# A change to a kernel

A Trainium2 kernel in raw Bass. Each change is traced through the code before it is run; then its result is given, and at the end why.

## The inputs

From the reference program:

~~~python
D_MODEL = 1024
BATCH = 1
SEQ = 256
DEPTH = 2
GRID_W = 64
CTX_LEN = 256
CHUNK = 64
GLA_HEADS = 4
GLA_DK = 64
GLA_DV = 128
GLA_GATE_RANK = 16
GLA_GATE_TAU = 16.0
ATT_Q_HEADS = 8
ATT_KV_HEADS = 2
ATT_HEAD_DIM = 64
ATT_GROUP = ATT_Q_HEADS // ATT_KV_HEADS
ROPE_AXIS_DIM = ATT_HEAD_DIM // 2
ROPE_THETA = 10000.0
Q_BLOCK = 128
HGRN_HEADS = 8
HGRN_DF = 128
HGRN_DV = D_MODEL // HGRN_HEADS
D_FF = ((8 * D_MODEL + 3 * 256 - 1) // (3 * 256)) * 256
EVEN_SIZES = (GLA_HEADS * GLA_DK, GLA_HEADS * GLA_DK, GLA_HEADS * GLA_DV, GLA_HEADS * GLA_DV, 2 * GLA_GATE_RANK,
              ATT_Q_HEADS * ATT_HEAD_DIM, ATT_KV_HEADS * ATT_HEAD_DIM, ATT_KV_HEADS * ATT_HEAD_DIM)
ODD_SIZES = (HGRN_HEADS * HGRN_DF,) * 3 + (HGRN_HEADS * HGRN_DV,) * 2
EVEN_MIX = GLA_HEADS * GLA_DV + ATT_Q_HEADS * ATT_HEAD_DIM
ODD_MIX = HGRN_HEADS * HGRN_DV
N_HEADS = 16
N_KV_HEADS = 4
HEAD_DIM = D_MODEL // N_HEADS
GROUP = N_HEADS // N_KV_HEADS
ROT_DIM = HEAD_DIM // 4
TOP_K = 2
def setup_inputs(seed=0):
    out = dict(first_inputs(seed))
    for name, value in second_inputs(seed + 1).items():
        if name != "x":
            out[name + "_2"] = value
    return out
def setup_inputs(seed=0):
    import zlib
    import numpy as np
    out = dict(_drawn_inputs(seed))
    spreads = {}
    factors = {'gla_b_gate': 4.051,
     'gla_out_norm': 10.73,
     'att_q_norm': 8.0,
     'att_k_norm': 8.0,
     'hgrn_lower_bounds': 7.287,
     'hgrn_out_norm': 14.629,
     'sinks_2': 8.0,
     'norm_post_mix': 3.277,
     'norm_pre_ffn': 2.768,
     'norm_post_ffn': 3.286}
    for name, (base, spread) in spreads.items():
        noise = np.random.default_rng([zlib.crc32(name.encode()), seed]).standard_normal(out[name].shape)
        drawn = base * np.exp(spread * noise) if base else spread * noise
        out[name] = jnp.asarray(drawn.astype(out[name].dtype))
    for name, factor in factors.items():
        out[name] = (out[name] * factor).astype(out[name].dtype)
    return out
~~~

## The kernel

This version passes the check below. Parts that the changes do not touch are left out, as marked.

~~~python
from contextlib import ExitStack
import numpy as np
import concourse.bass as bass
from concourse import mybir
F32 = mybir.dt.float32
I32 = mybir.dt.int32
U32 = mybir.dt.uint32
ALU = mybir.AluOpType
ACT = mybir.ActivationFunctionType
AX = mybir.AxisListType
P = 128
D = 1024
KD = D // P
# ... lines 14 to 19 left out
EPS_RMS = 1e-6
EPS_LN = 1e-5
LEVELS = (64, 32, 16, 8, 4, 2, 1)
NL = 1 + len(LEVELS)
# ... lines 24 to 39 left out
def constants():
# ... lines 41 to 55 left out
    for d in range(2):
        sums = np.zeros((NL, P, P), np.float32)
        masks = np.zeros((NL, P, P), np.float32)
        sums[0] = (t <= x) if d == 0 else (t >= x)
        for n, h in enumerate(LEVELS):
            mid = x // (2 * h) * (2 * h) + h
            upper = x >= mid
            if d == 0:
                sums[n + 1] = np.where(upper, (t >= mid) & (t <= x), (t > x) & (t < mid))
            else:
                sums[n + 1] = np.where(upper, (t >= mid) & (t < x), (t >= x) & (t < mid))
# ... lines 67 to 70 left out
        c[:, C_SUM + d * NL * P:C_SUM + (d + 1) * NL * P] = sums.transpose(1, 0, 2).reshape(P, -1)
# ... lines 72 to 88 left out
        self.handle, self.owner, self.base = handle, owner, START
    def at(self, n):
        return self.base + n
    def passed(self, n):
        self.base += n
class Chain:
    def __init__(self, handle):
        self.handle, self.n = handle, 0
# ... lines 97 to 107 left out
def program(nc, a, out):
# ... lines 109 to 113 left out
    def sb(cx, name, shape, dt=F32):
        return cx.enter_context(nc.sbuf_tensor(unique(name), shape, dt))
    def pb(cx, name, shape, dt=F32):
# ... lines 117 to 127 left out
    act_chain, dve_chain, pool_chain = Chain(sem("act_chain")), Chain(sem("dve_chain")), Chain(sem("pool_chain"))
# ... lines 129 to 131 left out
    X = sb(root, "X", [P, 4, D])
# ... lines 133 to 144 left out
    link_v = lambda ins: dve_chain.link(nc.vector, ins)
    link_g = lambda ins: pool_chain.link(nc.gpsimd, ins)
# ... lines 147 to 169 left out
    def slot_view(j, rows, width):
        return ring_buf[:, ring.slot(j), 0:rows * width].rearrange("p (k n) -> p k n", k=rows)
    def stream(sp, j, src, turn=0):
        rows, width = src.shape[1], src.shape[2]
        sp.wait_ge(ring_free[ring.slot(j)].handle, START + ring.round(j) + turn)
        sp.dma_start(slot_view(j, rows, width), src).then_inc(ring_loaded[ring.slot(j)], 16)
    def await_item(pe, j, turn=0):
        pe.wait_ge(ring_loaded[ring.slot(j)], 16 * (ring.round(j) + 1) + 16 * turn)
    def free_item(j):
        nc.tensor.drain().then_inc(ring_free[ring.slot(j)].handle, 1)
    def by_rows(w):
        return w.rearrange("(k p) n -> p k n", p=P)
    s_norm = {n: signal(n, o) for n, o in (
        ("norm_sums", "scalar"), ("norm_rstd", "gpsimd"), ("norm_scaled", "vector"), ("norm_psum", "tensor"),
        ("norm_out_v", "vector"), ("norm_out_a", "scalar"))}
    s_tr = {n: signal(n, o) for n, o in (
        ("turn_psum", "tensor"), ("turn_taken", "scalar"))}
    def turn(src, tiles, parts=KD):
        with ExitStack() as cx:
            ps = [pb(cx, f"ps_turn{i}", [P, KD, P]) for i in range(2)]
            S = s_tr
            @block.tensor
            def _(pe):
                for i, t in enumerate(tiles):
                    pe.wait_ge(S["turn_taken"].handle, S["turn_taken"].at(i - 1))
                    for k in range(parts):
                        mm = nc.tensor.transpose(ps[i % 2][:, k, :], src(t, k), ident)
                    mm.then_inc(S["turn_psum"].handle, 1)
            @block.scalar
            def _(act):
                for i, t in enumerate(tiles):
                    act.wait_ge(S["turn_psum"].handle, S["turn_psum"].at(i + 1))
                    nc.scalar.activation(hT[:, 0:parts, t * P:(t + 1) * P], ps[i % 2][:, 0:parts, :], ACT.Copy)\
                        .then_inc(S["turn_taken"].handle, 1)
            for s in S.values():
                s.passed(len(tiles))
            meet()
    s_lin = {n: signal(n, o) for n, o in (
        ("lin_psum", "tensor"), ("lin_taken_a", "scalar"), ("lin_taken_v", "vector"))}
    def linear(w, tiles, take, cuts, parts=KD):
        with ExitStack() as cx:
            ps = [pb(cx, f"ps_lin{i}", [P, 512]) for i in range(4)]
            S = s_lin
            groups = [(j, t, lo + o, min(lo + o + step, hi), o) for j, (lo, hi, step) in enumerate(cuts)
                      for t in tiles for o in range(0, hi - lo, step)]
            @block.sync
            def _(sp):
                for j, (lo, hi, step) in enumerate(cuts):
                    stream(sp, j, by_rows(w)[:, :, lo:hi])
            @block.tensor
            def _(pe):
                for n, (j, t, lo, hi, o) in enumerate(groups):
                    if n == 0 or groups[n - 1][0] != j:
                        await_item(pe, j)
                    reader = S["lin_taken_a"] if n % 2 == 0 else S["lin_taken_v"]
                    pe.wait_ge(reader.handle, reader.at(n // 2 - 1))
                    view = slot_view(j, parts, cuts[j][1] - cuts[j][0])
                    for k in range(parts):
                        mm = nc.tensor.matmul(ps[n % 4][:, 0:hi - lo], hT[:, k, t * P:(t + 1) * P],
                                              view[:, k, o:o + hi - lo], start=k == 0, stop=k == parts - 1)
                    mm.then_inc(S["lin_psum"].handle, 1)
                    if n + 1 == len(groups) or groups[n + 1][0] != j:
                        free_item(j)
            @block.scalar
            def _(act):
                for n, (j, t, lo, hi, o) in enumerate(groups):
                    if n % 2 == 0:
                        act.wait_ge(S["lin_psum"].handle, S["lin_psum"].at(n + 1))
                        take(nc.scalar, t, lo, hi, ps[n % 4][:, 0:hi - lo]).then_inc(S["lin_taken_a"].handle, 1)
            @block.vector
            def _(dve):
                for n, (j, t, lo, hi, o) in enumerate(groups):
                    if n % 2 == 1:
                        dve.wait_ge(S["lin_psum"].handle, S["lin_psum"].at(n + 1))
                        take(nc.vector, t, lo, hi, ps[n % 4][:, 0:hi - lo]).then_inc(S["lin_taken_v"].handle, 1)
            S["lin_psum"].passed(len(groups))
            S["lin_taken_a"].passed((len(groups) + 1) // 2)
            S["lin_taken_v"].passed(len(groups) // 2)
            ring.pos += len(cuts)
            meet()
    def copy_on(eng, dst, src):
        return nc.scalar.activation(dst, src, ACT.Copy) if eng is nc.scalar else nc.vector.tensor_copy(dst, src)
    s_post = {n: signal(n, o) for n, o in (
        ("post_sums", "scalar"), ("post_added", "vector"), ("post_gate", "tensor"), ("post_gate_taken", "scalar"),
        ("post_rstd", "gpsimd"), ("ln_var", "vector"))}
    class GatedSeam:
        def __init__(self, cx, layer, site, following, tiles):
            self.layer, self.site, self.following, self.tiles = layer, site, following, tiles
# ... lines 258 to 264 stand in the diff
        def pe_begin(self, pe):
            for w in sorted(set(self.which)):
                for h in range(2):
                    at = 32 * (h if self.site == 0 else 2 + h)
                    mm = nc.tensor.matmul(self.gates[w][:, h * 512:(h + 1) * 512], sel(w, 2, at),
                                          mod_lines[at:at + 2, self.layer, self.site, :], start=True, stop=True)
            mm.then_inc(s_post["post_gate"].handle, 1)
        def act_begin(self, act):
            act.wait_ge(s_post["post_gate"].handle, s_post["post_gate"].at(1))
            for w in sorted(set(self.which)):
                last = nc.scalar.activation(self.rows[:, w, :], self.gates[w], ACT.Copy, scale=D ** 0.5)
            last.then_inc(s_post["post_gate_taken"].handle, 1)
        def pool_begin(self, pool):
            pass
        def dve_begin(self, dve):
            pass
        def act_room(self, act):
            pass
        def pe_room(self, pe, i):
            if i == 0:
                pe.wait_ge(s_post["post_gate_taken"].handle, s_post["post_gate_taken"].at(1))
        def act_first(self, act, i):
            self.y_done(act, i)
# ... lines 288 to 294 stand in the diff
            t, w = self.tiles[i], self.which[i]
# ... lines 296 to 306 stand in the diff
                r = self.rstd[:, 0, i:i + 1]
# ... lines 308 to 340 stand in the diff
            t, w, half = self.tiles[i], self.which[i], KD // 2
            act.wait_ge(s_norm["norm_psum"].handle, s_norm["norm_psum"].at(i + 1))
            if self.following is None:
                last = nc.scalar.activation(hT[:, 0:half, t * P:(t + 1) * P], self.turned[i % 2][:, 0:half, :], ACT.Copy)
            else:
                layer, site = self.following
                for k in range(half):
                    last = nc.scalar.activation(hT[:, k, t * P:(t + 1) * P], self.turned[i % 2][:, k, :], ACT.Identity,
                                                bias=mod_shift[:, layer, site, k, w:w + 1],
                                                scale=mod_gain[:, layer, site, k, w:w + 1])
            last.then_inc(s_norm["norm_out_a"].handle, 1)
        def dve_out(self, dve, i):
            t, w, half = self.tiles[i], self.which[i], KD // 2
            dve.wait_ge(s_norm["norm_psum"].handle, s_norm["norm_psum"].at(i + 1))
            if self.following is None:
                last = nc.vector.tensor_copy(hT[:, half:KD, t * P:(t + 1) * P], self.turned[i % 2][:, half:KD, :])
            else:
                layer, site = self.following
                for k in range(half, KD):
                    last = nc.vector.tensor_scalar(hT[:, k, t * P:(t + 1) * P], self.turned[i % 2][:, k, :],
                                                   mod_gain[:, layer, site, k, w:w + 1],
                                                   mod_shift[:, layer, site, k, w:w + 1], ALU.mult, ALU.add)
            last.then_inc(s_norm["norm_out_v"].handle, 1)
        def dve_end(self, dve):
            pass
# ... lines 366 to 374 stand in the diff
        nt = len(tiles)
        with ExitStack() as cx:
            if begun is None:
                ps_y = [pb(cx, f"ps_project{i}", [P, D]) for i in range(2)]
                turned = [pb(cx, f"ps_turned{i}", [P, KD, P]) for i in range(2)]
            else:
                ps_y = [begun[:, 2 * i:2 * i + 2, :].rearrange("p h n -> p (h n)") for i in range(2)]
                turned = [begun[:, 4 + 2 * i:6 + 2 * i, :].rearrange("p h (k n) -> p (h k) n", n=P) for i in range(2)]
            k_first = 0 if begun is None else KD - 1
            S = s_lin
            def y_done(eng, i):
                eng.wait_ge(S["lin_psum"].handle, S["lin_psum"].at(i + 1))
            gates = [x[:, :, :].rearrange("p k n -> p (k n)") for x in turned] if begun is None else \
                [begun[:, 4 + 2 * i:6 + 2 * i, :].rearrange("p h n -> p (h n)") for i in range(2)]
            seam.attach(gates, turned, lambda i: ps_y[i % 2][:, :], lambda i: Y[:, tiles[i], :], y_done)
            if begun is None:
                @block.sync
                def _(sp):
                    for h in range(2):
                        stream(sp, h, by_rows(w)[:, :, h * 512:(h + 1) * 512])
            @block.gpsimd
            def _(pool):
                seam.pool_begin(pool)
                seam.pool_steps(pool)
            @block.tensor
            def _(pe):
# ... lines 401 to 407 stand in the diff
                        view = slot_view(h, KD, 512)
                        for k in range(k_first, KD):
                            mm = nc.tensor.matmul(ps_y[i % 2][:, h * 512:(h + 1) * 512], of(k, t), view[:, k, :],
                                                  start=k == 0, stop=k == KD - 1)
                    mm.then_inc(S["lin_psum"].handle, 1)
                    if i >= 1:
                        seam.pe_turn(pe, i - 1)
                for h in range(2):
                    free_item(h)
                seam.pe_turn(pe, nt - 1)
            @block.scalar
            def _(act):
                seam.act_begin(act)
                for i in range(nt):
                    seam.act_first(act, i)
                    if i >= 1:
                        seam.act_out(act, i - 1)
                    seam.act_second(act, i)
                seam.act_out(act, nt - 1)
            @block.vector
            def _(dve):
                for i in range(nt):
                    seam.dve_first(dve, i)
                    if i >= 1:
                        seam.dve_out(dve, i - 1)
                    seam.dve_second(dve, i)
                seam.dve_out(dve, nt - 1)
                seam.dve_end(dve)
            S["lin_psum"].passed(nt)
            seam.passed()
            ring.pos += 2
            meet()
    s_ffn = {n: signal(n, o) for n, o in (
        ("ffn_gate", "tensor"), ("ffn_up", "tensor"), ("ffn_silu", "scalar"), ("ffn_hidden", "vector"),
        ("ffn_down", "tensor"), ("ffn_added", "vector"))}
    def feed_forward(w_gate, w_up, w_down, cuts, tiles, Y, seam, late=lambda dve: None):
        nt, wide, first_col = len(tiles), len(tiles) * P, tiles[0] * P
        nb = [(hi - lo) // P for lo, hi in cuts]
        at = [sum(nb[:j]) for j in range(len(cuts))]
        total, chunks, resident = sum(nb), len(cuts), nt == 2
        with ExitStack() as cx:
            silu = sb(cx, "ffn_silu_buf", [P, 2, wide])
            hidT = sb(cx, "ffn_hiddenT", [P, max(nb), wide])
            bank_g, bank_u = pb(cx, "ps_ffn_gate", [P, 2, 512]), pb(cx, "ps_ffn_up", [P, 2, 512])
            ps_g, ps_u = ([bank[:, i, :] for i in range(2)] for bank in (bank_g, bank_u))
            ps_y = [pb(cx, f"ps_ffn_down{i}", [P, 2, 512]) for i in range(2)]
            flat_y = [x[:, :, :].rearrange("p h n -> p (h n)") for x in ps_y]
            S = s_ffn
            def y_done(eng, i):
                ready = S["ffn_down"] if resident else S["ffn_added"]
                eng.wait_ge(ready.handle, ready.at((chunks - 1) * nt + i + 1))
            seam.attach(flat_y, [b[:, :, :].rearrange("p h (k n) -> p (h k) n", n=P) for b in (bank_g, bank_u)],
                        lambda i: flat_y[i] if resident else Y[:, tiles[i], :], lambda i: Y[:, tiles[i], :], y_done)
            @block.gpsimd
            def _(pool):
                seam.pool_begin(pool)
                seam.pool_steps(pool)
            @block.sync
            def _(sp):
                for j, (lo, hi) in enumerate(cuts):
                    stream(sp, 3 * j, by_rows(w_gate)[:, :, lo:hi])
                    stream(sp, 3 * j + 1, by_rows(w_up)[:, :, lo:hi])
                    stream(sp, 3 * j + 2, by_rows(w_down)[:, lo // P:hi // P, :])
            @block.tensor
            def _(pe):
                def product(ps, view, i):
                    for k in range(KD):
                        mm = nc.tensor.matmul(ps[:, 0:wide], view[:, k, i * P:(i + 1) * P],
                                              hT[:, k, first_col:first_col + wide], start=k == 0, stop=k == KD - 1)
                    return mm
                def hidden(j):
                    view_g, view_u = (slot_view(3 * j + x, KD, nb[j] * P) for x in range(2))
                    for i in range(nb[j]):
                        n = at[j] + i
                        if i == 0:
                            await_item(pe, 3 * j)
                        pe.wait_ge(S["ffn_silu"].handle, S["ffn_silu"].at(n - 1))
                        product(ps_g[n % 2], view_g, i).then_inc(S["ffn_gate"].handle, 1)
                        if i == nb[j] - 1:
                            free_item(3 * j)
# ... lines 488 to 492 left out
                def down(j):
                    view = slot_view(3 * j + 2, nb[j], D)
                    await_item(pe, 3 * j + 2)
                    for i, t in enumerate(tiles):
# ... lines 497 to 500 left out
                        for h in range(2):
                            for b in range(nb[j]):
                                if i == 0 and h == 0 and b in (0, nb[j] - 1):
                                    ready = at[j] + nb[j] - (1 if b == 0 else 0)
                                    pe.wait_ge(S["ffn_hidden"].handle, S["ffn_hidden"].at(ready))
# ... lines 506 to 580 left out
    GH, GK, GV, RANK = 4, 64, 128, 16
    O_Q, O_K, O_V, O_G, O_Z = 0, 256, 512, 1024, 1536
    O_AQ, O_AK, O_AV, O_END = 1568, 2080, 2208, 2336
# ... lines 584 to 586 left out
    class PairTables:
        def __init__(self, cx):
            self.sums = sb(cx, "pair_sum_table", [P, 2, NL, P])
# ... lines 590 to 592 left out
        def loads(self):
            return ((self.sums[:, :, :, :].rearrange("p d l n -> p (d l n)"), a["table"][:, C_SUM:C_REST]),
                    (self.rest[:, :, :].rearrange("p d n -> p (d n)"), a["table"][:, C_REST:C_MASK]),
                    (self.mask[:, :, :, :].rearrange("p d l n -> p (d l n)"), a["table"][:, C_MASK:C_GRID]))
    def gla_pairs(A, g, T):
# ... lines 598 to 603 left out
        with ExitStack() as cx:
# ... lines 605 to 613 left out
            made = lambda p, t: A[:, t, (O_AK, O_Q)[p]:(O_AK, O_Q)[p] + 2 * GV].rearrange("p (e n) -> p e n", e=2)
# ... lines 615 to 619 left out
            rstd = sb(cx, "pair_rstd_buf", [P, 4, GH])
            junk = sb(cx, "pair_junk", [P, GV])
# ... lines 622 to 631 left out
            lanes = lambda e: slice(e * GK, (e + 1) * GK)
            @block.tensor
            def _(pe):
# ... lines 635 to 640 left out
                def sums(u):
                    pe.wait_ge(S["rec_decays"].handle, S["rec_decays"].at(u))
                    for h in range(2):
                        nc.tensor.matmul(ps_sums[:, h * 4:h * 4 + 4, :], gs(u), T.sums[:, units[u][1], h * 4:h * 4 + 4, :],
# ... lines 645 to 674 left out
                for u in range(3):
                    sums(u)
                pe.wait_ge(S["rec_qk_ready"].handle, S["rec_qk_ready"].at(2))
                for u in range(n):
                    scores(u)
                    if u + 3 < n:
                        sums(u + 3)
# ... lines 682 to 685 left out
            def _(act):
# ... lines 687 to 694 left out
                def square(p):
                    act.wait_ge(S["rec_state"].handle, S["rec_state"].at((p + 1) * per))
                    for t in range(4):
                        for e in range(2):
                            h = 2 * p + e
                            link_a(nc.scalar.activation(junk[:, :], made(p, t)[:, e, :], ACT.Square,
                                                        accum_out=squares[:, t, h:h + 1]))
# ... lines 702 to 713 left out
            def _(pool):
                for t in range(4):
                    gate = A[:, t, O_G:O_Z].rearrange("p (h n) -> p h n", h=GH)
                    link_g(nc.gpsimd.tensor_tensor(gate, gate, T.gain.unsqueeze(1).to_broadcast([P, GH, GV]),
# ... lines 718 to 739 left out
                link_g(nc.gpsimd.tensor_scalar(rstd[:, :, :], squares[:, :, :], 1.0 / GV, EPS_RMS, ALU.mult, ALU.add))
                r = rstd[:, :, :].rearrange("p t h -> p (t h)")
# ... lines 742 to 744 left out
            def _(dve):
# ... lines 746 to 762 left out
                def add_levels(u):
# ... lines 764 to 766 left out
                    nc.vector.tensor_reduce(summed[:, u % 2, :, :], masked[:, :, 0:4, :].rearrange("p e l n -> p e n l"),
                                            AX.X, ALU.add).then_inc(S["rec_summed"].handle, 1)
                def take(u):
                    p, d, t = units[u]
                    mine = made(p, t)
# ... lines 772 to 797 left out
                for t in range(4):
                    for h in range(GH):
                        gate = A[:, t, O_G + h * GV:O_G + (h + 1) * GV]
                        last = nc.vector.scalar_tensor_tensor(out=gate, in0=made(h // 2, t)[:, h % 2, :], scalar=rstd[:, t, h:h + 1],
# ... lines 802 to 816 left out
    def attend(A, q_col, k_col, v_col, kv_heads, q_tiles, room_T, made, mask=None, sinks=None, scale=1.0):
# ... lines 818 to 831 left out
        with ExitStack() as cx:
# ... lines 833 to 837 left out
            masked = sb(cx, "att_masked", [P, 2, 2, nkt * P]) if mask is not None else None
# ... lines 839 to 908 left out
            def _(act):
# ... lines 910 to 915 left out
                def softmax(u):
# ... lines 917 to 919 left out
                    src = ps_s[u % 2] if mask is None else masked[:, u % 2, :, :]
                    if sinks is not None:
                        nc.scalar.activation(stat[:, u % 4, 3, :], stat[:, u % 4, 3, :], ACT.Exp)
                    for h in range(2):
                        last = nc.scalar.activation(probs[:, u % 2, h, 0:nk], src[:, h, 0:nk], ACT.Exp,
                                                    bias=stat[:, u % 4, 0, h:h + 1], accum_out=stat[:, u % 4, 1, h:h + 1])
# ... lines 926 to 932 left out
                def take(u):
                    kv, qi, p = units[u]
                    act.wait_ge(S["att_out"].handle, S["att_out"].at(u + 1))
                    nc.scalar.activation(made(2 * kv + p, qi), ps_o[:, 0:P], ACT.Copy).then_inc(S["att_taken"].handle, 1)
# ... lines 937 to 948 left out
            def _(dve):
# ... lines 950 to 953 left out
                def maxima(u):
# ... lines 955 to 959 left out
                    if mask is not None:
# ... lines 961 to 963 left out
                    if sinks is None:
                        nc.vector.tensor_reduce(top, src, AX.X, ALU.max, negate=True).then_inc(S["att_max"].handle, 1)
                    else:
                        own = sinks[:, 4 * kv + 2 * p:4 * kv + 2 * p + 2]
                        link_v(nc.vector.tensor_reduce(top, src, AX.X, ALU.max))
# ... lines 969 to 978 left out
                def diagonal(u):
                    total, inverse = stat[:, u % 4, 1, :], stat[:, u % 4, 2, :]
                    dve.wait_ge(S["att_probs"].handle, S["att_probs"].at(u + 1))
                    if sinks is not None:
# ... lines 983 to 1010 left out
    def opening(A):
# ... lines 1012 to 1020 left out
        with ExitStack() as cx:
# ... lines 1022 to 1027 left out
            xn = A[:, 3, 0:2 * D].rearrange("p (b n) -> p b n", b=2)
            sums = sb(cx, "open_sums", [P, 4])
            rstd = sb(cx, "open_rstd", [P, 4])
            junk = hT[:, 0:2, :].rearrange("p k n -> p (k n)")
# ... lines 1032 to 1051 left out
            S, N, L = s_open, s_norm, s_lin
# ... lines 1053 to 1069 left out
            def _(sp):
                sp.dma_start(X[:, 0:2, :], a["ctx"].rearrange("o (t p) d -> p (o t) d", p=P)).then_inc(tokens_loaded, 16)
                sp.dma_start(X[:, 2:4, :], a["x"].rearrange("o (t p) d -> p (o t) d", p=P)).then_inc(tokens_loaded, 16)
                for j, (k, rows) in enumerate(first_rows):
                    stream(sp, j, by_rows(a["mod_w"][0])[:, k:k + rows, 0:2048])
# ... lines 1075 to 1090 left out
            def _(pe):
# ... lines 1092 to 1099 left out
                for j, (k0, rows) in enumerate(first_rows):
                    await_item(pe, j)
                    view = slot_view(j, rows, 2048)
                    for k in range(rows):
# ... lines 1104 to 1120 left out
                def turn_tile(i):
                    pe.wait_ge(N["norm_scaled"].handle, N["norm_scaled"].at(i + 1))
# ... lines 1123 to 1182 left out
            def _(act):
# ... lines 1184 to 1188 left out
                for i, t in enumerate(ALL_TILES):
                    nc.scalar.activation(junk, X[:, t, :], ACT.Square, accum_out=sums[:, i:i + 1])\
                        .then_inc(N["norm_sums"].handle, 1)
                    act.wait_ge(N["norm_sums"].handle, N["norm_sums"].at(i + 1))
# ... lines 1193 to 1230 left out
            def _(pool):
                def lines(q):
# ... lines 1233 to 1236 left out
                    load(pool, "pool", *[
# ... lines 1238 to 1242 left out
                        for j in range(4) if names[j // 2] is not None])
# ... lines 1244 to 1248 left out
                pool.wait_ge(N["norm_sums"].handle, N["norm_sums"].at(4))
                link_g(nc.gpsimd.tensor_scalar(rstd[:, :], sums[:, :], 1.0 / D, EPS_RMS, ALU.mult, ALU.add))
                nc.gpsimd.tensor_tensor(rstd[:, :], rstd[:, :], half_power.to_broadcast([P, 4]), ALU.pow)\
                    .then_inc(N["norm_rstd"].handle, 1)
# ... lines 1253 to 1260 left out
                for i, t in enumerate(QK_TILES):
                    pool.wait_ge(Q["qk_squares"].handle, Q["qk_squares"].at(i + 1))
                    r = qk_rstd[:, t, :]
                    link_g(nc.gpsimd.tensor_scalar(r, r, 1.0 / ATT_D, EPS_RMS, ALU.mult, ALU.add))
# ... lines 1265 to 1267 left out
            def _(dve):
# ... lines 1269 to 1275 left out
                def scaled(i):
                    if i >= 2:
                        dve.wait_ge(N["norm_psum"].handle, N["norm_psum"].at(i - 1))
                    nc.vector.tensor_scalar(xn[:, i % 2, :], X[:, ALL_TILES[i], :], rstd[:, i:i + 1], None, ALU.mult)\
                        .then_inc(N["norm_scaled"].handle, 1)
                def rows(q):
# ... lines 1282 to 1298 left out
                dve.wait_ge(N["norm_rstd"].handle, N["norm_rstd"].at(1))
                scaled(0)
                scaled(1)
                rows(0)
# ... lines 1303 to 1323 left out
                def squares(i):
# ... lines 1325 to 1329 left out
                    nc.vector.tensor_reduce(qk_rstd[:, t, :], sq.rearrange("p (h e) -> p h e", e=ATT_D), AX.X, ALU.add)\
# ... lines 1331 to 1352 left out
                for n in range(ng):
# ... lines 1354 to 1358 left out
                    for q in finished(n):
                        rows(q)
# ... lines 1361 to 1386 left out
            for n in ("norm_sums", "norm_scaled", "norm_psum", "norm_out_v", "norm_out_a"):
                N[n].passed(4)
            N["norm_rstd"].passed(1), loads_ready.passed(8)
# ... lines 1390 to 1395 left out
    def first_layer_even(A, g, T):
        attended = lambda b, t: A[:, t, O_AQ + b * P:O_AQ + (b + 1) * P]
        @block.gpsimd
        def _(pool):
            load(pool, "pool", *T.loads())
            made = ring_buf[:, ring.slot(3), KD * 512 + 1024:KD * 512 + 3072].rearrange("p (t n) -> p t n", t=4)
            for t in range(4):
                link_g(nc.gpsimd.tensor_copy(g[:, t, :, :].rearrange("p d n -> p (d n)"), made[:, t, :]))
# ... lines 1404 to 1409 left out
    def finish(tiles):
        done = sem("out_written")
        @block.sync
        def _(sp):
            n = 2 * len(tiles)
            for i, t in enumerate(tiles):
                for h in range(2):
                    sp.wait_ge(s_ple["ple_added"].handle, s_ple["ple_added"].at(2 * i + h + 1 - n))
                    sp.dma_start(out[0, i * P:(i + 1) * P, h * 512:(h + 1) * 512], X[:, t, h * 512:(h + 1) * 512])\
# ... lines 1419 to 1431 left out
    def odd_mixer(O, bank):
        w = by_rows(a["odd_w_in"][0])
        col = lambda which, h: w[:, :, bass.ds(h * P + which * D, P)]
        Q, FF, FB, I, OG = range(5)
# ... lines 1436 to 1442 left out
        with ExitStack() as cx:
# ... lines 1444 to 1460 left out
            lb = sb(cx, "hg_lb", [2, D])
            lb1 = sb(cx, "hg_lb1", [2, D])
# ... lines 1463 to 1478 left out
            rstd = sb(cx, "hg_rstd", [P, 2, 2])
            gain = sb(cx, "hg_gain", [P, P])
            junk = sb(cx, "hg_junk", [P, P])
# ... lines 1482 to 1490 left out
            mine = lambda U: slice((UNITS[U % 4][1] - 2) * P, (UNITS[U % 4][1] - 1) * P)
# ... lines 1492 to 1515 left out
            def _(pool):
# ... lines 1517 to 1524 left out
                def keys(h, d):
# ... lines 1526 to 1529 left out
                    for x in (1, 2, 4, 8, 16, 32):
# ... lines 1531 to 1534 left out
                        if x < 32:
                            link_g(last)
# ... lines 1537 to 1541 left out
                def roots(h):
                    r = rstd[:, h % 2, :]
                    pool.wait_ge(S["rec_squares"].handle, S["rec_squares"].at(h + 1))
                    link_g(nc.gpsimd.tensor_scalar(r, squares[:, h % 2, :], 1.0 / P, EPS_RMS, ALU.mult, ALU.add))
# ... lines 1546 to 1711 left out
            def _(act):
# ... lines 1713 to 1757 left out
                def square(h):
                    act.wait_ge(S["rec_state"].handle, S["rec_state"].at(4 * h + 4))
                    for i in range(2):
                        link_a(nc.scalar.activation(junk[:, :], o[:, h % 2, i, :], ACT.Square,
                                                    accum_out=squares[:, h % 2, i:i + 1]))
# ... lines 1763 to 1798 left out
            def _(dve):
# ... lines 1800 to 1882 left out
                def add_levels(U):
# ... lines 1884 to 1886 left out
                    nc.vector.tensor_reduce(summed[:, U % 2, :], masked[:, 0:4, :].rearrange("p l n -> p n l"), AX.X,
# ... lines 1888 to 1900 left out
                def readout(h):
                    dve.wait_ge(S["rec_rms"].handle, S["rec_rms"].at(h + 1))
                    for i in range(2):
                        last = nc.vector.scalar_tensor_tensor(out=O[:, i, h * P:(h + 1) * P], in0=o[:, h % 2, i, :],
                                                              scalar=rstd[:, h % 2, i:i + 1], in1=og[:, h % 2, i, :],
# ... lines 1906 to 1979 left out
    EXPERTS = 8
# ... lines 1981 to 2044 left out
        def passed(self):
            GatedSeam.passed(self)
            for x in s_rot.values():
                x.passed(1)
            loads_ready.passed(2)
# ... lines 2050 to 2067 left out
    class LayerNormSeam:
        def __init__(self, cx, layer, site, tiles, kept, deferred=False):
            self.layer, self.site, self.tiles, self.kept, self.deferred = layer, site, tiles, kept, deferred
            self.gain = sb(cx, "ln_gain", [P, D])
            self.shift = sb(cx, "ln_shift", [P, D])
            self.stats = sb(cx, "ln_stats", [P, 2, 2, 6])
            self.mv = sb(cx, "ln_mv", [P, 2, 2])
        def attach(self, gates, turned, made, room, y_done):
            self.turned, self.made, self.room, self.y_done = turned, made, room, y_done
# ... lines 2077 to 2098 left out
        def dve_first(self, dve, i):
            x, mv = X[:, self.tiles[i], :], self.mv[:, i, :]
            self.y_done(dve, i)
            link_v(nc.vector.scalar_tensor_tensor(out=x, in0=x, scalar=ALPHA, in1=self.made(i), op0=ALU.mult,
# ... lines 2103 to 2106 left out
            nc.vector.bn_aggr(mv, self.stats[:, i, :, :]).then_inc(s_post["ln_var"].handle, 1)
            dve.wait_ge(s_post["post_rstd"].handle, s_post["post_rstd"].at(i + 1))
            nc.vector.tensor_scalar(self.room(i), x, mv[:, 0:1], mv[:, 1:2], ALU.subtract, ALU.mult)\
                .then_inc(s_norm["norm_scaled"].handle, 1)
        def pool_steps(self, pool):
            for i in range(len(self.tiles)):
                pool.wait_ge(s_post["ln_var"].handle, s_post["ln_var"].at(i + 1))
                var = self.mv[:, i, 1:2]
                link_g(nc.gpsimd.tensor_scalar(var, var, 1.0, EPS_LN, ALU.mult, ALU.add))
                nc.gpsimd.tensor_tensor(var, var, half_power, ALU.pow).then_inc(s_post["post_rstd"].handle, 1)
        def dve_second(self, dve, i):
# ... lines 2118 to 2121 left out
            dve.wait_ge(s_norm["norm_scaled"].handle, s_norm["norm_scaled"].at(i + 1))
            x = X[:, self.tiles[i], :]
            link_v(nc.vector.tensor_tensor(x, self.room(i), self.gain[:, :], ALU.mult))
            if i < len(self.tiles) - 1:
                link_v(nc.vector.tensor_tensor(x, x, self.shift[:, :], ALU.add))
        def dve_end(self, dve):
            if self.deferred:
                return
            x = X[:, self.tiles[-1], :]
            link_v(nc.vector.tensor_tensor(x, x, self.shift[:, :], ALU.add))
        def dve_late(self, dve):
            dve.wait_ge(loads_ready.handle, loads_ready.at(0))
            dve.wait_ge(s_norm["norm_scaled"].handle, s_norm["norm_scaled"].at(0))
            for i, t in enumerate(self.tiles):
                link_v(nc.vector.tensor_tensor(X[:, t, :], self.room(i), self.gain[:, :], ALU.mult))
            for t in self.tiles:
                last = nc.vector.tensor_tensor(X[:, t, :], X[:, t, :], self.shift[:, :], ALU.add)
            link_v(last)
        def pe_turn(self, pe, i):
            pe.wait_ge(s_norm["norm_scaled"].handle, s_norm["norm_scaled"].at(i + 1))
            for k in range(KD):
                mm = nc.tensor.transpose(self.turned[i % 2][:, k, :], self.room(i)[:, k * P:(k + 1) * P], ident)
            mm.then_inc(s_norm["norm_psum"].handle, 1)
        def act_out(self, act, i):
            t = self.tiles[i]
            act.wait_ge(s_norm["norm_psum"].handle, s_norm["norm_psum"].at(i + 1))
# ... lines 2148 to 2150 left out
            last.then_inc(s_norm["norm_out_a"].handle, 1)
        def dve_out(self, dve, i):
            t = self.tiles[i]
            dve.wait_ge(s_norm["norm_psum"].handle, s_norm["norm_psum"].at(i + 1))
# ... lines 2155 to 2157 left out
            last.then_inc(s_norm["norm_out_v"].handle, 1)
        def passed(self):
            for k in ("norm_scaled", "norm_psum", "norm_out_a", "norm_out_v"):
                s_norm[k].passed(len(self.tiles))
            s_post["ln_var"].passed(len(self.tiles)), s_post["post_rstd"].passed(len(self.tiles))
            loads_ready.passed(1)
# ... lines 2164 to 2194 left out
    def per_layer_input(layer, kept, last_one, late):
        tiles, S = LAT_TILES, s_ple
        with ExitStack() as cx:
            G = sb(cx, "ple_gate_buf", [P, 2, D])
            inT = sb(cx, "ple_inT", [P, 2, 2, P])
            ps_gate = [pb(cx, f"ps_ple_gate{i}", [P, D]) for i in range(2)]
            ps_proj = [pb(cx, f"ps_ple_proj{i}", [P, D]) for i in range(2)]
# ... lines 2202 to 2209 left out
            def _(pe):
# ... lines 2211 to 2214 left out
                for i, t in enumerate(tiles):
                    for h in range(2):
                        cols = slice(h * 512, (h + 1) * 512)
# ... lines 2218 to 2220 left out
                        for k in range(KD):
                            mm = nc.tensor.matmul(ps_gate[i][:, cols], hT[:, k, t * P:(t + 1) * P], view[:, k, :],
# ... lines 2223 to 2227 left out
                        view = slot_view(2, 2, D)
                        for k in range(2):
                            mm = nc.tensor.matmul(ps_proj[i][:, cols], inT[:, i, k, :], view[:, k, cols],
# ... lines 2231 to 2234 left out
                if not last_one:
                    for i, t in enumerate(tiles):
                        for h in range(2):
                            pe.wait_ge(S["ple_added"].handle, S["ple_added"].at(2 * i + h + 1))
                            for k in range(h * 4, h * 4 + 4):
                                mm = nc.tensor.transpose(turned[i][:, k, :], X[:, t, k * P:(k + 1) * P], ident)
                            mm.then_inc(S["ple_psum"].handle, 1)
            @block.scalar
            def _(act):
                act.wait_ge(S["ple_in_psum"].handle, S["ple_in_psum"].at(1))
                nc.scalar.activation(inT[:, :, :, :], ps_in, ACT.Copy).then_inc(S["ple_in_taken"].handle, 1)
                for i in range(2):
                    for h in range(2):
                        cols = slice(h * 512, (h + 1) * 512)
                        act.wait_ge(S["ple_gate"].handle, S["ple_gate"].at(2 * i + h + 1))
                        nc.scalar.activation(G[:, i, cols], ps_gate[i][:, cols], ACT.Sigmoid)\
# ... lines 2251 to 2256 left out
            def _(dve):
                late(dve)
                for i, t in enumerate(tiles):
                    for h in range(2):
                        cols = slice(h * 512, (h + 1) * 512)
                        dve.wait_ge(S["ple_sigmoid"].handle, S["ple_sigmoid"].at(2 * i + h + 1))
                        dve.wait_ge(S["ple_proj"].handle, S["ple_proj"].at(2 * i + h + 1))
                        link_v(nc.vector.tensor_tensor(G[:, i, cols], G[:, i, cols], ps_proj[i][:, cols], ALU.mult))
                        nc.vector.tensor_tensor(X[:, t, cols], X[:, t, cols], G[:, i, cols], ALU.add)\
# ... lines 2266 to 2318 left out
    def experts(Y, router):
        S = s_moe
        with ExitStack() as cx:
# ... lines 2322 to 2340 left out
            ye = sb(cx, "moe_ye", [ROOM, D])
# ... lines 2342 to 2353 left out
            def room_of(item, rows, width):
                return slots[item % 3][:, 0:rows * width].rearrange("p (k n) -> p k n", k=rows)
# ... lines 2356 to 2380 left out
            def _(dve):
# ... lines 2382 to 2433 left out
                rows = lambda r: r.unsqueeze(1).to_broadcast([1, 16, EXPERTS])
                off, inside, low, val = (grid[:, j, :, :] for j in range(4))
                link_v(nc.vector.tensor_tensor(off, number.unsqueeze(2).to_broadcast([1, 16, EXPERTS]), rows(start_),
                                               ALU.subtract))
                link_v(nc.vector.tensor_tensor(inside, off, rows(cnt), ALU.is_lt))
                link_v(nc.vector.tensor_scalar(low, off, 0.0, None, ALU.is_ge))
                link_v(nc.vector.tensor_tensor(inside, inside, low, ALU.mult))
                link_v(nc.vector.tensor_tensor(low, inside, rows(first_code), ALU.mult))
# ... lines 2442 to 2444 left out
                link_v(nc.vector.tensor_tensor(low, inside, rows(number[:, 0:EXPERTS]), ALU.mult))
                link_v(nc.vector.tensor_reduce(tabf[:, 0, :], val, AX.X, ALU.add))
                link_v(nc.vector.tensor_reduce(tabf[:, 1, :], low, AX.X, ALU.add))
# ... lines 2448 to 2463 left out
            def _(sp):
                for j in range(3):
                    sp.wait_ge(ring_free[ring.slot(j)].handle, START + ring.round(j))
                def one_pass(p):
                    e = p if isinstance(p, int) else \
                        sp.value_load(table[0:1, 1, bass.ds(p, 1)], min_val=0, max_val=EXPERTS - 1)
                    def fetch(item, rows, width, src):
# ... lines 2471 to 2475 left out
                        sp.dma_start(room_of(item, rows, width), src).then_inc(moe_loaded[item % 3], 16)
                    for c in range(NP + 1):
# ... lines 2478 to 2482 left out
                        if c > 0:
                            o, width = PIECES[c - 1]
                            src = a["w_exp_down_2"][0][bass.ds(e, 1), o:o + width, :]
                            fetch(DOWN_ITEM[c - 1], width // P, D, src.rearrange("o (k p) n -> p (o k) n", p=P))
# ... lines 2487 to 2493 left out
            def _(pe):
                def landed(item, p):
                    pe.wait_ge(moe_loaded[item % 3], 16 * (item // 3 + 1) + 16 * NP * p)
                def gather(p):
                    pe.wait_ge(S["moe_pick"].handle, S["moe_pick"].at(1) + p)
                    for k in range(KD):
                        for i in range(2):
                            mm = nc.tensor.matmul(ps_t[:, k, 0:ROOM], X[:, 2 + i, k * P:(k + 1) * P], pick[:, i, :],
# ... lines 2502 to 2538 left out
                def down(p, n0, c):
# ... lines 2540 to 2544 left out
                    blocks, w = width // P, room_of(DOWN_ITEM[c], width // P, D)
# ... lines 2546 to 2638 left out
            def _(dve):
# ... lines 2640 to 2665 left out
                def add(p):
                    for i, ps in enumerate((ps_y[:, :], ps_t[:, :, :].rearrange("p k n -> p (k n)"))):
                        dve.wait_ge(S["moe_scatter"].handle, S["moe_scatter"].at(i - 1) + p * 2)
                        if isinstance(p, int) and p == 1:
                            made = nc.vector.tensor_copy(Y[:, 2 + i, :], ps)
                        else:
                            dve.wait_ge(S["moe_added"].handle, S["moe_added"].at(i - 3) + p * 2)
                            made = nc.vector.tensor_tensor(Y[:, 2 + i, :], Y[:, 2 + i, :], ps, ALU.add)
                        made.then_inc(S["moe_added"].handle, 1)
# ... lines 2675 to 2693 left out
    def rest():
        O = X[:, 0:2, :]
        banks = ExitStack()
        bank = pb(banks, "ps_odd", [P, 8, 512])
        odd_mixer(O, bank)
        with ExitStack() as cx:
            kept = Kept(cx)
            Y = sb(cx, "Y2", [P, 4, D])
# ... lines 2702 to 2728 left out
    with ExitStack() as cx:
        A = sb(cx, "even_A", [P, 4, O_END])
# ... lines 2731 to 2734 left out
        with ExitStack() as cy:
            project(a["even_w_out"][0], ALL_TILES, A[:, :, 0:D], GatedSeam(cy, 0, 0, (0, 1), ALL_TILES),
                    lambda k, t: hT[:, k, t * P:(t + 1) * P] if k < 4 else
                    A[:, t, O_AQ + (k - 4) * P:O_AQ + (k - 3) * P])
    with ExitStack() as cx:
        Y = sb(cx, "Y", [P, 4, D])
# ... lines 2741 to 2764 left out
~~~

## The check

Each version is built for the chip and then run in the instruction-level simulator with its race detector on. The run must end, and the outputs must be finite and agree with the reference within bounds. A version can fail by a data race, a semaphore race, a deadlock, NaN or inf, wrong values, a read of memory that it has not written, or a refusal by the build. The simulator fills memory that was never written with NaN and refuses most reads of bytes that still belong to an earlier tile. The race detector takes semaphore waits and drains, with what follows from them, as order. Queue order serves between TensorE's matmuls and transposes, except in the row-tile case below; on another engine it does not order a compute instruction's write after an earlier compute instruction's read, whatever the distance. It also counts as data races, when nothing orders them, two engines on one PSUM bank and 32-partition quadrant, reads included; two matmuls from different row tiles of one tiling mode into one bank and quadrant; and two Pool instructions in which different Q7 cores both read or both write the same 16 partitions, the cores being counted from each operand's start partition. A wait on an engine's compute instruction covers its earlier compute instructions. Most reads of SBUF or PSUM bytes last written under another tensor's name are refused, padding included.

## Change 1, to the kernel above

~~~diff
--- before.py
+++ after.py
@@ -258,7 +258,8 @@
             self.which = [0 if t in LAT_TILES else 1 for t in tiles]
             self.rows = sb(cx, "seam_gate_rows", [P, 2, D])
             self.junk = sb(cx, "seam_junk", [P, D])
-            self.sums = sb(cx, "seam_sums", [P, 2, 4])
+            self.gated = sb(cx, "seam_gated", [P, D])
+            self.sums = sb(cx, "seam_sums", [P, 3, 4])
             self.rstd = sb(cx, "seam_rstd", [P, 2, 4])
         def attach(self, gates, turned, made, room, y_done):
             self.gates, self.turned, self.made, self.room, self.y_done = gates, turned, made, room, y_done
@@ -288,7 +289,7 @@
             if i > 0 and self.following is None:
                 act.wait_ge(s_post["post_sums"].handle, s_post["post_sums"].at(i))
             elif i > 0:
-                act.wait_ge(s_norm["norm_sums"].handle, s_norm["norm_sums"].at(i))
+                act.wait_ge(s_norm["norm_sums"].handle, s_norm["norm_sums"].at(2 * i))
             nc.scalar.activation(self.junk[:, :], self.made(i), ACT.Square, accum_out=self.sums[:, 0, i:i + 1])\
                 .then_inc(s_post["post_sums"].handle, 1)
         def dve_first(self, dve, i):
@@ -296,11 +297,16 @@
             if i == 0:
                 dve.wait_ge(s_post["post_gate_taken"].handle, s_post["post_gate_taken"].at(1))
             self.y_done(dve, i)
+            dve.wait_ge(s_post["post_sums"].handle, s_post["post_sums"].at(i + 1))
+            if i > 0:
+                dve.wait_ge(s_post["post_added"].handle, s_post["post_added"].at(2 * i))
+            link_v(nc.vector.tensor_tensor(self.gated[:, :], self.made(i), self.rows[:, w, :], ALU.mult))
             dve.wait_ge(s_post["post_rstd"].handle, s_post["post_rstd"].at(i + 1))
-            link_v(nc.vector.scalar_tensor_tensor(out=self.room(i), in0=self.made(i), scalar=self.rstd[:, 0, i:i + 1],
-                                                  in1=self.rows[:, w, :], op0=ALU.mult, op1=ALU.mult))
-            nc.vector.tensor_tensor(X[:, t, :], X[:, t, :], self.room(i), ALU.add)\
-                .then_inc(s_post["post_added"].handle, 1)
+            for h in range(2):
+                x = X[:, t, h * 512:(h + 1) * 512]
+                nc.vector.scalar_tensor_tensor(out=x, in0=self.gated[:, h * 512:(h + 1) * 512],
+                                               scalar=self.rstd[:, 0, i:i + 1], in1=x, op0=ALU.mult, op1=ALU.add)\
+                    .then_inc(s_post["post_added"].handle, 1)
         def pool_steps(self, pool):
             for i in range(len(self.tiles)):
                 pool.wait_ge(s_post["post_sums"].handle, s_post["post_sums"].at(i + 1))
@@ -308,33 +314,37 @@
                 link_g(nc.gpsimd.tensor_scalar(r, self.sums[:, 0, i:i + 1], 1.0, D * EPS_RMS, ALU.mult, ALU.add))
                 nc.gpsimd.tensor_tensor(r, r, half_power, ALU.pow).then_inc(s_post["post_rstd"].handle, 1)
                 if self.following is not None:
-                    pool.wait_ge(s_norm["norm_sums"].handle, s_norm["norm_sums"].at(i + 1))
+                    pool.wait_ge(s_norm["norm_sums"].handle, s_norm["norm_sums"].at(2 * i + 2))
                     r = self.rstd[:, 1, i:i + 1]
-                    link_g(nc.gpsimd.tensor_scalar(r, self.sums[:, 1, i:i + 1], 1.0, D * EPS_RMS, ALU.mult, ALU.add))
+                    link_g(nc.gpsimd.tensor_scalar(r, self.sums[:, 1, i:i + 1], self.sums[:, 2, i:i + 1],
+                                                   D * EPS_RMS, ALU.add, ALU.add))
                     nc.gpsimd.tensor_tensor(r, r, half_power, ALU.pow).then_inc(s_norm["norm_rstd"].handle, 1)
         def act_second(self, act, i):
             if self.following is None:
                 return
-            act.wait_ge(s_post["post_added"].handle, s_post["post_added"].at(i + 1))
             act.wait_ge(s_post["post_sums"].handle, s_post["post_sums"].at(i + 1))
-            nc.scalar.activation(self.junk[:, :], X[:, self.tiles[i], :], ACT.Square,
-                                 accum_out=self.sums[:, 1, i:i + 1]).then_inc(s_norm["norm_sums"].handle, 1)
+            for h in range(2):
+                act.wait_ge(s_post["post_added"].handle, s_post["post_added"].at(2 * i + h + 1))
+                cols = slice(h * 512, (h + 1) * 512)
+                nc.scalar.activation(self.junk[:, cols], X[:, self.tiles[i], cols], ACT.Square,
+                                     accum_out=self.sums[:, 1 + h, i:i + 1]).then_inc(s_norm["norm_sums"].handle, 1)
         def dve_second(self, dve, i):
             if self.following is None:
                 return
             dve.wait_ge(s_norm["norm_rstd"].handle, s_norm["norm_rstd"].at(i + 1))
-            nc.vector.tensor_scalar(self.room(i), X[:, self.tiles[i], :], self.rstd[:, 1, i:i + 1], D ** 0.5,
-                                    ALU.mult, ALU.mult).then_inc(s_norm["norm_scaled"].handle, 1)
+            for h in range(2):
+                cols = slice(h * 512, (h + 1) * 512)
+                nc.vector.tensor_scalar(self.room(i)[:, cols], X[:, self.tiles[i], cols], self.rstd[:, 1, i:i + 1],
+                                        D ** 0.5, ALU.mult, ALU.mult).then_inc(s_norm["norm_scaled"].handle, 1)
         def pe_turn(self, pe, i):
             src = X[:, self.tiles[i], :] if self.following is None else self.room(i)
-            if self.following is None:
-                pe.wait_ge(s_post["post_added"].handle, s_post["post_added"].at(i + 1))
-            else:
-                pe.wait_ge(s_norm["norm_scaled"].handle, s_norm["norm_scaled"].at(i + 1))
+            ready = s_post["post_added"] if self.following is None else s_norm["norm_scaled"]
             if i >= 2:
                 pe.wait_ge(s_norm["norm_out_v"].handle, s_norm["norm_out_v"].at(i - 1))
                 pe.wait_ge(s_norm["norm_out_a"].handle, s_norm["norm_out_a"].at(i - 1))
             for k in range(KD):
+                if k % (KD // 2) == 0:
+                    pe.wait_ge(ready.handle, ready.at(2 * i + 1 + k // (KD // 2)))
                 mm = nc.tensor.transpose(self.turned[i % 2][:, k, :], src[:, k * P:(k + 1) * P], ident)
             mm.then_inc(s_norm["norm_psum"].handle, 1)
         def act_out(self, act, i):
@@ -366,9 +376,9 @@
         def passed(self):
             n = len(self.tiles)
             s_post["post_gate"].passed(1), s_post["post_gate_taken"].passed(1)
-            s_post["post_sums"].passed(n), s_post["post_added"].passed(n), s_post["post_rstd"].passed(n)
-            for k in ("norm_sums", "norm_rstd", "norm_scaled") if self.following is not None else ():
-                s_norm[k].passed(n)
+            s_post["post_sums"].passed(n), s_post["post_added"].passed(2 * n), s_post["post_rstd"].passed(n)
+            if self.following is not None:
+                s_norm["norm_sums"].passed(2 * n), s_norm["norm_rstd"].passed(n), s_norm["norm_scaled"].passed(2 * n)
             for k in ("norm_psum", "norm_out_a", "norm_out_v"):
                 s_norm[k].passed(n)
     def project(w, tiles, Y, seam, of=lambda k, t: hT[:, k, t * P:(t + 1) * P], begun=None):
@@ -401,7 +411,7 @@
                 seam.pe_begin(pe)
                 for i, t in enumerate(tiles):
                     if i >= 2:
-                        pe.wait_ge(s_post["post_added"].handle, s_post["post_added"].at(i - 1))
+                        pe.wait_ge(s_post["post_added"].handle, s_post["post_added"].at(2 * (i - 1)))
                     for h in range(2):
                         if i == 0 and begun is None:
                             await_item(pe, h)
~~~

### Trace

1. Hunks in order.
 - Init: adds `gated` [P, D]. `sums` grows from 2 to 3 rows.
 - `act_first`: the norm_sums wait becomes `at(2 * i)`.
 - `dve_first`: waits post_sums. Product `gated` = made * rows, then two `scalar_tensor_tensor` halves into X, each incrementing post_added. `room(i)` is no longer written here.
 - `pool_steps`: norm_sums wait `at(2 * i + 2)`. The two partial sums are added through a pointer scalar.
 - `act_second`: two halves of `junk` and X, sums rows 1 and 2, two norm_sums increments.
 - `dve_second`: two halves of `room(i)`, two norm_scaled increments.
 - `pe_turn`: waits at k = 0 and k = 4 on `2 * i + 1` and `2 * i + 2`.
 - `passed`: 2n for post_added, norm_sums and norm_scaled.
 - `project`: room wait `at(2 * (i - 1))`.

2. Semaphore counts with nt = 4. post_added holds 2, 4, 6, 8 after tiles 0 to 3. norm_sums and norm_scaled hold the same values when `following` is set. Is each base advance equal? `passed(2 * n)` gives 8 for all three, while post_sums, post_rstd and norm_rstd keep one increment per tile and `passed(n)`. With `following` None, norm_sums and norm_scaled are neither raised nor passed. The counts agree.

3. Do other users of these semaphores assume one increment per tile? `LayerNormSeam` raises norm_scaled once per tile and passes `len(self.tiles)`. The opening raises its own four and passes 4. Each site starts at its own base, so mixed rates do no harm. `project` waits on post_added only for `i >= 2`. A LayerNorm seam's printed `stats` and `mv` hold two tiles, so that branch is not taken. The subclass near line 2044 calls `GatedSeam.passed(self)`, so it inherits the new counts. Its overrides, if any, are left out.

4. `gated` across trips. Tile 0: no earlier reader. Tile 1 writes `gated` while the tile 0 halves read it. Queue order does not order this write after read, but `dve.wait_ge(... post_added.at(2 * i))` = at(2) needs both halves of tile 0. Tile 3 waits at(6), all of tiles 0 to 2. This closes.

5. `gated` read after write. The product goes through `link_v`, whose body is left out. The old code relied on it the same way between writing and reading `self.room(i)`, and `dve_late` relies on it on `x`, so it is a completion wait on the Vector chain. The post_rstd wait alone would not cover the product. The two X halves are columns 0:512 and 512:1024, disjoint, and each reads and writes its own elements in place.

6. PSUM: does the product meet ScalarE's Square on the same bank? `made(i)` is `ps_y[i % 2]` in `project` and `flat_y[i]` in the resident feed-forward. The Trainium skill's PSUM page counts read against read on one bank and quadrant as a collision. Formerly post_rstd gave the order. Now the product runs before post_rstd, but `dve.wait_ge(s_post["post_sums"].handle, ...at(i + 1))` sits in front of it, and the Square itself carries that increment. During the product of tile i, ScalarE may proceed to act_out(i-1) on `turned`, or wait in act_second(i). Its Square of tile i+1 needs norm_sums, or with `following` None touches the other pair of banks. A [P, D] fp32 tensor is 4 KiB, exactly two banks, so no bank is shared.

7. TensorE reuse of `ps_y`. At i = 2 it writes `ps_y[0]`, waiting at(2), both halves of tile 0. At i = 3 it waits at(4), tile 1. The last reader of `ps_y[0]` is the product, which precedes those halves on Vector and was linked. ScalarE's Square of that tile precedes the product. This closes, and the old formula left undoubled would have failed; it was doubled.

8. First product reads `rows`. The wait on post_gate_taken at i == 0 stands before it, and its increment is on the last activation, covering both w. Gate banks are also the `turned` banks in `project`: pe_turn(0) writes `turned[0]` after post_added 1 or norm_scaled 1, both after Vector's wait on post_gate_taken. Ordered.

9. ScalarE's `junk`. act_first(1) with `following` waits norm_sums at(2), both halves of act_second(0). act_second(i) waits post_sums at(i+1), so the full-width write is over before the halves. The halves are disjoint. With `following` None the post_sums wait separates the successive writes. Each accumulator output has its own column: row 0, 1 or 2.

10. Pool. The wait `2 * i + 2` covers both accumulators. The value is sums1 + sums2 + D*EPS, against the former 1.0*sum + D*EPS; the same up to rounding. A pointer scalar [P, 1] with an immediate second scalar is the form `dve_second` uses, and the operands lie in SBUF at fp32. Is that mixed form legal on Pool? The Trainium skill states no bar for it, and it does not say so expressly either; a small doubt stays. The cores each read and write their own 16 partitions. The `tensor_scalar` before the pow is linked.

11. `dve_second` reads X after norm_rstd at(i+1). That follows Pool's wait on norm_sums, which follows ScalarE's wait on post_added 2i+2, so both X halves have landed. Writing `room(i)`: in the non-resident feed-forward room and made are the same Y tile. The product that reads Y was linked, and the Square reading it precedes post_sums. In `project` of the even layer, room is A columns 0:1024, while the lhsT views for k >= 4 begin at column 1568. Disjoint.

12. `pe_turn`. k = 0..3 read columns 0:512 after count 2i+1; k = 4..7 read 512:1024 after 2i+2. For i = 3 these are 7 and 8, the last increments made. Could a half increment arrive out of order? Both come from Vector, whose queue the skill's TensorE page calls strict FIFO, and the opening already raises norm_scaled on two adjacent instructions. The reuse waits for `turned[i % 2]` stand before the k loop, and norm_psum is still raised after k = 7, so the readers start only when both banks are complete.

13. With `following` None, `room(i)` is no longer written. Does anything read it? `pe_turn` takes X in that case, and `act_out` and `dve_out` take `turned`. The printed code shows no other reader.

14. Deadlock. dve_first(i) needs act_first(i), which needs act_second(i-1), which needs post_added 2i from dve_first(i-1). ScalarE's act_out(i-1) stands after act_first(i) and needs pe_turn(i-1), which needs dve_second(i-1), earlier on Vector. TensorE at tile i waits only for tile i-2. No cycle.

15. Values: (made * rows) * rstd + X equals the old (made * rstd) * rows + X apart from rounding order. All SBUF inputs start at partition 0, so the quadrant hazard does not arise.

16. Space grows by 4096 + 16 bytes per partition for each live seam. Ring size and several buffers are left out, so the total cannot be formed. This is the main residual risk.

17. Weighing: no fault found. The riskiest new access is Vector's early read of `made(i)` in PSUM, closed by the new wait on post_sums `at(i + 1)`; next is the reuse of `gated`, closed by the wait on post_added `at(2 * i)`. What remains is an unseen space limit or an unseen user of a doubled count. The forecast is a pass.

Verdict before the run: it passes the check (chance of passing: 85 in 100).

### Result

The version passed the check. It also gave the right result on a Trainium2 chip.

## Why change 1 passed

A near version failed with a data race:

~~~text
PsumBankConflict: PSUM bank conflict (core 0): Activation READ(ps_project0) and the earlier DVE READ(ps_project0) both use PSUM bank 0, partitions 0-31, and nothing orders them: the earlier instruction is DVE instruction #334 and engine Activation is only synchronized with DVE instructions through #333.
Prior Instruction I-3411 : DVE TensorTensor wait:S[lin_psum]>=29 out=[dt.float32@seam_gated_set:[[1024, 128], [1, 1024]]] in=[dt.float32@ps_project0_set:[[1024, 128], [1, 1024]], dt.float32@seam_gate_rows_set+1024:[[2048, 128], [1, 1024]]] op=AluOpType.mult  update:S[dve_chain]++1
[cut]
~~~

From that version to this one:

~~~diff
--- before.py
+++ after.py
@@ -298,4 +298,7 @@
                 dve.wait_ge(s_post["post_gate_taken"].handle, s_post["post_gate_taken"].at(1))
             self.y_done(dve, i)
+            dve.wait_ge(s_post["post_sums"].handle, s_post["post_sums"].at(i + 1))
+            if i > 0:
+                dve.wait_ge(s_post["post_added"].handle, s_post["post_added"].at(2 * i))
             link_v(nc.vector.tensor_tensor(self.gated[:, :], self.made(i), self.rows[:, w, :], ALU.mult))
             dve.wait_ge(s_post["post_rstd"].handle, s_post["post_rstd"].at(i + 1))
~~~

The riskiest spot is the new product in `dve_first`, which reads `self.made(i)` into `gated` before the `post_rstd` wait. In `project`, `made(i)` is the PSUM tensor `ps_y[i % 2]`, and ScalarE's Square in `act_first` reads the same tensor. Both engines are released by the same `y_done` count. Formerly the Vector read of `made(i)` came after `post_rstd`. Pool raises that only after `post_sums`, which the Square itself increments, so the order came for free.

Moving the read earlier loses that order. `dve.wait_ge(s_post["post_sums"].handle, s_post["post_sums"].at(i + 1))` restores it.

The near version lacks this wait. Its message names I-3411, the `mult` into `seam_gated`, waiting only `lin_psum` >= 29, against an Activation read of `ps_project0` on bank 0, partitions 0-31. The partner is likely the Square of the same tile; the printed part names no id. The deciding rule is in the message and the PSUM page: two engines on one bank and quadrant collide even when both only read.

The near version also lacks the `post_added` wait at `2 * i`. That wait orders the rewrite of `gated` after the previous tile's two halves have read it. The message does not test that part; removing it alone is not run.

The trace in hindsight. The forecast was right. Step 6 decided it: it named the read-against-read collision and the `post_sums` wait that closes it, as the near version's message confirms. Step 4 closed the reuse of `gated`.

Step 14 is false where it says "TensorE at tile i waits only for tile i-2". For i >= 1 the same trip also runs `seam.pe_turn(pe, i - 1)`, which waits for tile i-1's counts, 2i-1 and 2i. Those need no later tile, so there is still no cycle.

Step 7 is false where it says that the old formula left undoubled would have failed. Before the matmuls of tile i, for i >= 2, TensorE has already run `seam.pe_turn(pe, i - 2)` in the trip before. That call waits for both counts of tile i-2, which follow that tile's product, so the order would have held. The doubled wait is right but not what closes the reuse of `ps_y`.

The pass settles step 10's doubt about the mixed scalar form on Pool and step 16's space doubt. Step 5 rested on the left-out body of `link`, step 3 on unseen overrides, and step 16 on unseen sizes.

To carry over. When a PSUM read is moved ahead of a wait, check which other engine's read of that bank and quadrant the wait used to order. Two reads collide too, so the moved read needs to be ordered against that reader again, here by its own wait on that reader's increment.
